# A change to a kernel

A Trainium2 kernel in raw Bass. Each change is traced through the code before it is run; then its result is given, and at the end why.

## The inputs

From the reference program:

~~~python
D_MODEL = 1024
BATCH = 1
SEQ = 512
DEPTH = 1
POOL_WINDOWS = (2, 4, 8, 16)
POOL_GROUPS = len(POOL_WINDOWS)
POOL_WIDTH = D_MODEL
POOL_GROUP = POOL_WIDTH // POOL_GROUPS
SGU_CHUNK = 128
SGU_WIDTH = D_MODEL
SGU_HEADS = 8
SGU_HEAD_DIM = SGU_WIDTH // SGU_HEADS
N_BRANCHES = 2
IN_WIDTH = POOL_WIDTH + 2 * SGU_WIDTH + N_BRANCHES * D_MODEL
D_FF = 2816
CONV_WIDTH = 3
PLE_DIM = 256
EPS = 1e-6
DEPTH_2 = 2
N_MIXERS = 2
A_HEADS = 16
A_KV_HEADS = 2
A_HEAD_DIM = 64
WINDOW = 128
BLOCK = 128
NUM_BUCKETS = 32
MAX_DISTANCE = 128
B_HEADS = 16
Q_LORA = 256
KV_LORA = 128
QK_NOPE = 64
QK_ROPE = 32
V_DIM = 64
ROPE_BASE = 10000.0
NEG = -1e30
N_A_LAYERS = (DEPTH_2 + 1) // 2
N_B_LAYERS = DEPTH_2 // 2
A_IN_COLS = (A_HEADS + 2 * A_KV_HEADS) * A_HEAD_DIM
B_IN_COLS = Q_LORA + KV_LORA + QK_ROPE
_drawn_inputs = setup_inputs
def setup_inputs(seed=0):
    out = dict(first_inputs(seed))
    for name, value in second_inputs(seed + 1).items():
        if name != "x":
            out[name + "_2"] = value
    return out
def setup_inputs(seed=0):
    import zlib
    import numpy as np
    out = dict(_drawn_inputs(seed))
    spreads = {}
    factors = {'sgu_norm': 8.0,
     'b_spatial': 3.188,
     'conv_b': 3.411,
     'ple_norm': 6.614,
     'a_q_gain_2': 6.822,
     'a_k_gain_2': 6.367,
     'a_sinks_2': 3.137,
     'b_q_norm_2': 8.0,
     'b_kv_norm_2': 5.158,
     'b_q_gain_2': 8.0,
     'b_k_gain_2': 7.998}
    for name, (base, spread) in spreads.items():
        noise = np.random.default_rng([zlib.crc32(name.encode()), seed]).standard_normal(out[name].shape)
        drawn = base * np.exp(spread * noise) if base else spread * noise
        out[name] = __import__('jax').numpy.asarray(drawn.astype(out[name].dtype))
    for name, factor in factors.items():
        out[name] = (out[name] * factor).astype(out[name].dtype)
    return out
~~~

## The kernel

This version passes the check below. Parts that the changes do not touch are left out, as marked.

~~~python
import math
from contextlib import ExitStack
import numpy as np
import concourse.bass as bass
from concourse import mybir
F32 = mybir.dt.float32
F32R = mybir.dt.float32r
BF16 = mybir.dt.bfloat16
I32 = mybir.dt.int32
ALU = mybir.AluOpType
ACT = mybir.ActivationFunctionType
AX = mybir.AxisListType
T, D, DFF = 512, 1024, 2816
EPS = 1e-6
NEG = -1e30
# ... lines 16 to 21 stand in the diff
            return n
        return min(31, 16 + int(math.log(n / 16) / math.log(8) * 16))
# ... lines 24 to 26 left out
        self.events, self.vacant, self.latest, self.final = {}, {}, {}, False
    def at(self, name):
        if name in self.events:
            return self.events[name]
        assert not self.final, name
        return None, 0
# ... lines 33 to 40 left out
    def up(self, *names, free=None):
        self.n += self.step
        event = (self.sem, self.n)
        if not self.table.final:
            for name in names:
                assert name not in self.table.events, name
                self.table.events[name] = event
            for name in free if isinstance(free, list) else [free] if free else []:
                self.table.vacant.setdefault(name, []).append(event)
        self.table.latest[self.engine] = event
        return self.sem, self.step
# ... lines 52 to 54 left out
    def wait_ge(self, sem, value):
        if value and self.known.get(sem.name, 0) < value:
            self.known[sem.name] = value
            self.e.wait_ge(sem, value)
# ... lines 59 to 63 left out
class Ring:
    def __init__(self, slots, home, before):
        self.slots, self.home, self.before = list(slots), home, before
        self.holder, self.i = [None] * len(slots), -1
    def take(self, name):
        assert name not in self.home, name
        self.i = (self.i + 1) % len(self.slots)
        self.home[name], self.before[name] = self.slots[self.i], self.holder[self.i]
        self.holder[self.i] = name
        return name
    def part(self, k):
        other = Ring(self.slots[-k:], self.home, self.before)
        other.holder = self.holder[-k:]
        self.slots, self.holder, self.i = self.slots[:-k], self.holder[:-k], -1
        return other
    def join(self, other):
        self.slots, self.holder = self.slots + other.slots, self.holder + other.holder
PARS = [("mix_norm", 8), ("pool_scale", 8), ("sgu_norm", 8), ("ffn_norm", 8), ("ple_norm", 8), ("final_norm", 8),
        ("ffn_norm1_2", 16), ("mix_norm_2", 16), ("ffn_norm2_2", 16), ("b_q_norm_2", 2), ("b_kv_norm_2", 1)]
def flat(ap):
# ... lines 84 to 87 left out
    return ap.rearrange(" ".join(names) + " -> (" + " ".join(names) + ")")
def weight_tiles(a):
    tiles = []
    def square(src, k, c0, w=256):
# ... lines 92 to 98 stand in the diff
                tiles.append((tag + "b", (h, j), square(wb, 8, off + 128 * c0 + 256 * j)))
            for i in range(4):
                if (tag, h) == ("s3", 2):
                    half, k0 = i // 2, c0 + n // 2 * (i % 2)
                    tiles.append((tag + "d", (h, i), [(0, n // 2, 512, wd[128 * k0:128 * (k0 + n // 2),
                                                                          512 * half:512 * half + 512])]))
                else:
                    tiles.append((tag + "d", (h, i), [(0, n, 256, wd[128 * c0:128 * (c0 + n), 256 * i:256 * i + 256])]))
# ... lines 107 to 115 left out
        tiles.append(("wa", i, square(a["w_branch_a"][0], 8, 256 * i)))
    for i in range(4):
        c0, k0 = 2048 + 512 * (i // 2), 512 * (i % 2)
# ... lines 119 to 123 left out
        tiles.append(("wb", i, square(a["w_branch_b"][0], 8, 256 * i)))
# ... lines 125 to 143 left out
    for i in range(2):
        for half in range(2):
            tiles.append(("bo", (i, half), [(0, 4, 512, a["b_w_out_2"][0][512 * i:512 * i + 512,
# ... lines 147 to 157 stand in the diff
        steps.append(step)
    def load():
        if now["load"] < NW:
            do("load", now["load"])
            now["load"] += 1
    def split():
        if now["split"] < NW:
            do("split", now["split"], now["low"])
            now["split"] += 1
    def next_tile(name, i, ahead=2):
# ... lines 168 to 177 stand in the diff
    def extra(n):
        for _ in range(n):
            if extras:
                extras.pop(0)()
    def hkeys():
# ... lines 183 to 185 left out
    def dense(names, n, K, src, vi=0, base=0, kw=0, scaled=False, wide=False, ring=None, frees=None):
        ready = hkeys() if src == "H" else pkeys()
        for b in names if wide else ():
            (ring or banks).take(b)
        if wide:
            do("dense_wide", names, n, vi, K, src, ready, base, kw)
            return
        for c, b in enumerate(names):
            (ring or banks).take(b)
            do("dense", b, n, vi, K, src, ready, base, kw + c, frees)
            norm_step()
        if scaled:
            scale(names)
# ... lines 199 to 202 left out
    def pair_p(q, kind, src, key):
        pv[q] += 1
        do("pair", q, pv[q], kind, src, key, pfree[q])
    def p_free(name, slots):
        do("mark", name)
        for q in slots:
            pfree[q] = (name, "pe")
    def h_new(name):
        do("h_read", name)
        now["h"] = name
    def h_pair(c, gname, base=0):
        do("h_pair", now["h"], c, xv[c], gname, base)
    def stats(c, nver):
        if c:
            tmps.take(("t_sq", nver, c))
        do("stats", nver, c, xv[c])
# ... lines 219 to 224 stand in the diff
        def first():
            banks.take(("b_cols", nver))
            tmps.take(("t_diag", nver))
            do("norm_cols", nver)
        def second():
            banks.take(("b_spread", nver))
            do("norm_spread", nver, R)
            now["R"] = nver
        todo[:] = [lambda: None] * (steps_at[1] + 1)
        todo[steps_at[0]], todo[steps_at[1]] = first, second
# ... lines 235 to 259 left out
    def ffn(tag, kind, nver=None, after=None, after_base=0, mid=None):
        for h, (c0, n) in enumerate(THIRDS):
# ... lines 262 to 265 left out
            for j in range(n // 2):
# ... lines 267 to 294 left out
                for c in range(2):
# ... lines 296 to 300 left out
                    if kind == "conv":
                        u = tmps.take(("t_b", tag, h, j, c))
                        do("conv", bb[c], u, 22 + c0 + 2 * j + c)
                        do("glu_conv", t, u)
                    else:
# ... lines 306 to 313 stand in the diff
                    mid()
                nd = next_tile(tag + "d", (h, i))
                if last:
                    out_rows(i, nd, n // 2, base)
                    continue
# ... lines 319 to 331 stand in the diff
    def out_rows(i, n, K, base):
        half, part = i // 2, i % 2
        for b in range(4):
            if part == 0:
                banks.take(("b_out", half, b))
            do("out_product", half, b, n, K, part, pkeys(), base + K * part)
            if part:
                do("out_add", half, b)
        do("used", n)
# ... lines 341 to 375 left out
    zeds.slots, zeds.holder = zeds.slots + [3], zeds.holder + [None]
# ... lines 377 to 396 left out
    zeds.slots, zeds.holder = zeds.slots[:1], zeds.holder[:1]
    tmps.join(zeds)
    def gate_tile(tag, i, ring=None):
        n = next_tile(tag, i)
        dense([(tag, i, c) for c in range(2)], n, 8, "H", ring=ring)
        do("used", n)
    held = banks.part(4)
# ... lines 404 to 430 left out
    banks.i = -1
# ... lines 432 to 444 left out
    for half in range(2):
# ... lines 446 to 449 left out
        for half in range(2):
# ... lines 451 to 491 left out
        extras.append(lambda h=h: do("fill", h))
# ... lines 493 to 551 left out
        extras.append(lambda ch=ch: do("bias_compare", ch))
# ... lines 553 to 567 left out
    now["low"] = "dve"
    p_free("a_done", range(16))
    extras.append(lambda: do("trig"))
# ... lines 571 to 585 stand in the diff
    held = {}
    def run(n):
        for j, c in units[:n]:
            base = bases[j % len(bases)]
# ... lines 590 to 604 left out
def attend_a_order(steps, banks, tmps, next_tile, norm_step, hkeys, pv, xv, h_new, h_pair, stats, add_x, do, dense):
    do("a_begin")
    n_kv = next_tile("akv", 0)
    for half in range(2):
# ... lines 609 to 618 left out
    def q_product(u, ring=None):
# ... lines 620 to 625 left out
            do("used", tile[g])
# ... lines 627 to 642 left out
    def values(h):
        slot = 4 + 2 * (h % 2)
        if h % 2 == 0:
            summed.take(("a_o", h // 2))
        do("a_values", h, [("p", slot + m, pv[slot + m]) for m in range(2)])
# ... lines 648 to 663 left out
    banks.i = banks.holder.index(("a_kt", 1))
# ... lines 665 to 671 left out
    for i in range(16 + LV):
# ... lines 673 to 702 left out
        if i == 11:
            h_new("s1")
# ... lines 705 to 711 stand in the diff
        banks.take(("b_c", i))
        (third if i < 2 else tmps).take(("t_bc", i))
        do("b_latent", i, n, hkeys())
# ... lines 715 to 730 left out
    def unit(g, u, ring=None):
# ... lines 732 to 737 left out
            do("used", tile[g // 2])
# ... lines 739 to 745 left out
    def out_unit(i, c):
        if c % 4 == 0:
            tile["out"] = next_tile("bo", (i, c // 4), 1)
        b = ("bo", i, c)
# ... lines 750 to 757 stand in the diff
    for u in (2, 3):
        unit(0, u)
# ... lines 760 to 788 left out
    for i in range(16 + LV):
# ... lines 790 to 797 left out
        for part in range(3) if i < 16 else ():
# ... lines 799 to 832 left out
            do("b_norm", g, 0, 16)
            do("b_scale", g)
# ... lines 835 to 840 stand in the diff
    for c in range(8):
        out_unit(1, c)
# ... lines 843 to 846 left out
def build(nc, a, out, ctx):
# ... lines 848 to 851 left out
    at, maybe = table.at, table.maybe
    def signal(engine, name, step=1):
# ... lines 854 to 859 stand in the diff
    Ph, Pl = sb("Ph", [128, 16, T], F32R), sb("Pl", [128, 16, T], F32R)
    M = sb("M", [128, 8, T])
    RAW = sb("RAW", [128, 2, 2048])
    Wh, Wl = sb("Wh", [128, 3, 2048], F32R), sb("Wl", [128, 3, 2048], F32R)
    NT = 4
    TMP = sb("TMP", [128, NT, 528])
    Z = sb("Z", [128, 2048])
    WS = sb("WS", [128, 2, T], F32R)
# ... lines 868 to 894 left out
    bank_full = signal("pe", "s_bank_full")
# ... lines 896 to 902 stand in the diff
        return ap.bitcast(F32)
# ... lines 904 to 910 stand in the diff
        return table.vacant[before[name]] if table.final else []
    def gone(name):
        return [at((name, e)) for e in ("pe", "act", "dve", "pool")]
    col, rows = {}, 0
    for name, n in PARS:
        col[name] = rows
# ... lines 917 to 923 left out
    def gain_of(name, c, base_):
        return gg[:, c:c + 1] if name is None else gain(name, c, base_)
    def mflat(a0, a1):
        return M[:, a0:a1, :].rearrange("p a b -> p (a b)")
    SQ = TMP[:, NT - 1, 16:528]
    SQ2 = Z[:, 512:1024]
    RVIEW = {"R0": ropt[:, :, :].rearrange("p a b -> p (a b)"), "RF": M[:, 6, :], "RP": Z[:, 1024:1536]}
    norm_R = {s[1]: s[2] for s in steps if s[0] == "norm_spread"}
# ... lines 932 to 953 left out
    SEG = [(0, 128), (128, 384), (384, 640), (640, 896)]
    TURNED = [((0, 0), (0, 1), (1, 1), (1, 2)), ((2, 2), (2, 3), (3, 3))]
    SPAN = [(0, 0, 0, 256, 0), (1, 0, 256, 256, 128), (2, 1, 0, 256, 256), (3, 1, 256, 128, 384)]
# ... lines 957 to 975 left out
    QK = [[(Hh[:, 4 + 2 * x + e, :], Hl[:, 4 + 2 * x + e, :]) for e in range(2)] for x in range(2)]
    PT = [[[pflat(W, 1536 + 1280 * y + z0, 1536 + 1280 * y + z1) for W in (Ph, Pl)]
# ... lines 978 to 989 left out
    def table_of(e, s):
# ... lines 991 to 1002 stand in the diff
        z = size(n)
# ... lines 1004 to 1009 stand in the diff
            mm(o, ll, rh, start=start, stop=False)
            mm(o, lh, rl, start=False, stop=False)
            return mm(o, lh, rh, start=False, stop=stop)
        def vacant(name):
            for event in vacated(name):
                pe.wait_ge(*event)
            return bank(name)
        def four(o, src, part=128):
# ... lines 1018 to 1028 left out
        for kind, *s in steps:
# ... lines 1030 to 1074 left out
            elif kind == "dense_wide":
                names, n, vi, K, src, keys, base, c0 = s
                wh, wl = weights(n, vi)
                xh, xl = act_pair(src)
                pe.wait_ge(*at(("w_lo", n)))
                for k0, k1 in ((0, K - 2), (K - 2, K)):
                    for c, b in enumerate(names):
                        o = vacant(b)
                        cc = slice(128 * (c0 + c), 128 * (c0 + c) + 128)
                        for k in range(k0, k1):
                            pe.wait_ge(*at(keys[base + k]))
                            ins = mm3(o, wh[:, k, cc], wl[:, k, cc], xh[:, base + k, :], xl[:, base + k, :], k == 0,
# ... lines 1087 to 1092 stand in the diff
                pe.wait_ge(*at(("w_lo", n)))
                o = vacant(b)
# ... lines 1095 to 1098 left out
                ins.then_inc(*bank_full.up(b))
# ... lines 1100 to 1360 left out
    def act_program(act):
        run = act.e.activation
        def vacant(name):
            for event in vacated(name):
                act.wait_ge(*event)
            return tmp(name)
        def all_gone(name):
            for event in gone(name):
                act.wait_ge(*event)
        for kind, *s in steps:
            if kind == "mark":
                table.alias((s[0], "act"), "act")
            elif kind == "split":
# ... lines 1374 to 1382 stand in the diff
                act.wait_ge(*at("ident"))
                run(sm[:, 13:14], ident[:, 0:1], ACT.Copy)
            elif kind == "x_in":
                c, = s
                if c % 2:
                    act.wait_ge(*at(("b_xin", c)))
                    run(X[:, c, :], bank(("b_xin", c)), ACT.Copy).then_inc(*act_out.up(("x", 0, c), free=("b_xin", c)))
            elif kind == "h_pair":
                ver, c, xver, gname, base = s
                act.wait_ge(*at(("x", xver, c)))
                act.wait_ge(*at("gains" if ver == "mix" else "par_turned"))
# ... lines 1394 to 1501 left out
            elif kind == "gelu":
                t, key = s
                act.wait_ge(*at(key))
                run(tmp(t), tmp(t), ACT.Gelu).then_inc(*act_out.up(("gelu", t)))
            elif kind == "ple":
# ... lines 1507 to 1510 left out
                run(M[:, c, :], bank(("ple", c)), ACT.Copy).then_inc(*act_out.up(("ple_m", c), free=("ple", c)))
            elif kind == "gate_x":
                cc, b, t, _ = s
                act.wait_ge(*at(("scaled", b)))
                run(vacant(t), bank(b), ACT.Sigmoid).then_inc(*act_out.up(("sigmoid", t), free=b))
# ... lines 1516 to 1522 stand in the diff
                act.wait_ge(*at("angle"))
                run(rope[:, 4, :], rope[:, 2, :], ACT.Sin).then_inc(*act_out.up("sine"))
                act.wait_ge(*at("coangle"))
                run(rope[:, 5, :], rope[:, 3, :], ACT.Sin).then_inc(*act_out.up("cosine"))
# ... lines 1527 to 1678 left out
    def dve_program(dve):
        tt, ts, stt, copy, reduce = (dve.e.tensor_tensor, dve.e.tensor_scalar, dve.e.scalar_tensor_tensor,
                                     dve.e.tensor_copy, dve.e.tensor_reduce)
        rsqrts = []
        def vacant(name):
            for event in vacated(name):
                dve.wait_ge(*event)
            return tmp(name)
        def all_gone(name):
            for event in gone(name):
                dve.wait_ge(*event)
        def rsqrt(dst, src, n, name, free=None):
# ... lines 1691 to 1716 left out
        def low_of(name, q, ver, src, hi, free):
            dve.wait_ge(*at(hi))
            tt(Pl[:, q, :], src, f(Ph[:, q, :]), ALU.subtract).then_inc(*pair_lo.up(("p", q, ver), free=free))
        for kind, *s in steps:
            if kind == "mark":
                table.alias((s[0], "dve"), "dve")
            elif kind == "split":
                n, low = s
# ... lines 1725 to 1734 stand in the diff
            elif kind == "params":
                o = bank(("b_par",))
# ... lines 1737 to 1739 left out
                ins.then_inc(*dve_out.up("par_turned", free=("b_par",)))
            elif kind == "x_in":
                c, = s
                if c % 2 == 0:
                    dve.wait_ge(*at(("b_xin", c)))
                    copy(X[:, c, :], bank(("b_xin", c))).then_inc(*x_new.up(("x", 0, c), free=("b_xin", c)))
            elif kind == "h_pair":
                ver, c, xver, gname, base = s
# ... lines 1748 to 2258 left out
    def pool_program(pool):
        memset, select, tt = pool.e.memset, pool.e.affine_select, pool.e.tensor_tensor
        for kind, *s in steps:
            if kind == "mark":
                table.alias((s[0], "pool"), "pool")
            elif kind == "consts":
# ... lines 2265 to 2273 left out
                select(out=ident[:, :], in_=ident[:, :], compare_op=ALU.not_equal, fill=1.0, base=0, pattern=[[-1, 128]],
                       channel_multiplier=1).then_inc(*pool_out.up("ident"))
                memset(maskb[:, :], 0.0).then_inc(*pool_out.up("maskb0"))
# ... lines 2277 to 2282 left out
                memset(TMP[:, :, 0:16], 0.0).then_inc(*pool_out.up("const"))
            elif kind == "split":
                n, low = s
# ... lines 2286 to 2295 stand in the diff
                    pool.wait_ge(*at(("sq_in", nv, c)))
                    pool.wait_ge(*at(("sq", nv, c - 1)))
                    tt(SQ, SQ, tmp(("t_sq", nv, c)), ALU.add).then_inc(
                        *pool_out.up(("sq", nv, c), free=("t_sq", nv, c)))
            elif kind == "stats2":
                c, _ = s
                if c:
                    pool.wait_ge(*at(("sq2_in", c)))
                    pool.wait_ge(*at(("sq2", c - 1)))
                    tt(SQ2, SQ2, tmp(("t_sq2", c)), ALU.add).then_inc(*pool_out.up(("sq2", c), free=("t_sq2", c)))
# ... lines 2306 to 2416 left out
    def sp_program(sp):
        dma = sp.e.dma_start
        pos = flat(a["positions_2"])
        for kind, *s in steps:
# ... lines 2421 to 2505 left out
            elif kind == "out_add":
                half, b = s
                sp.wait_ge(*at(("out_rows", half, b)))
# ... lines 2509 to 2512 left out
    norms = ["mix", "f", "ple", "s0", "a", "s1", "s2", "b", "s3"]
    sq_before = dict(zip(norms, [None] + norms))
    programs = (pe_program, act_program, dve_program, pool_program, sp_program)
# ... lines 2516 to 2522 stand in the diff
        one(Engine(engine))
# ... lines 2524 to 2544 left out
~~~

## The check

Each version is built for the chip and then run in the instruction-level simulator with its race detector on. The run must end, and the outputs must be finite and agree with the reference within bounds. A version can fail by a data race, a semaphore race, a deadlock, NaN or inf, wrong values, a read of memory that it has not written, or a refusal by the build. The simulator fills memory that was never written with NaN and refuses most reads of bytes that still belong to an earlier tile. The race detector takes semaphore waits and drains, with what follows from them, as order. Queue order serves between TensorE's matmuls and transposes, except in the row-tile case below; on another engine it does not order a compute instruction's write after an earlier compute instruction's read, whatever the distance. It also counts as data races, when nothing orders them, two engines on one PSUM bank and 32-partition quadrant, reads included; two matmuls from different row tiles of one tiling mode into one bank and quadrant; and two Pool instructions in which different Q7 cores both read or both write the same 16 partitions, the cores being counted from each operand's start partition. A wait on an engine's compute instruction covers its earlier compute instructions. Most reads of SBUF or PSUM bytes last written under another tensor's name are refused, padding included.

## Change 1, to the kernel above

~~~diff
--- before.py
+++ after.py
@@ -16,6 +16,12 @@
 ROPE_HALF = 16
 LOWEST = -3.0e38
 THIRDS = ((0, 8), (8, 8), (16, 6))
+FAST = ("s2", "s3")
+MIRROR = ("s3",)
+FIRST_PLACE = 0
+PRODUCTS = {1: (0, 0, 0, "fx"), 2: (0, 1, 1, "fz"), 3: (3, 0, 2, "fy"), 4: (2, 1, 6, "fx"), 5: (1, 0, 3, "fy"),
+            6: (1, 1, 5, "fx"), 7: (2, 0, 4, "fx")}
+PIECE_DONE = {0: (1, 2), 1: (5, 6), 2: (7, 4), 3: (3,)}
 def bucket_bounds():
     def bucket(n):
         if n < 16:
@@ -92,7 +98,27 @@
         return [(0, k, w, src[:, c0:c0 + w])]
     def rows4(src, i):
         return [(0, 2, 1024, src[256 * i:256 * i + 256, :])]
+    def ffn_fast(tag, wa, wb, wd):
+        def down(h):
+            c0, n = THIRDS[h]
+            for i in range(4):
+                if (tag, h) == ("s3", 2):
+                    half, k0 = i // 2, c0 + n // 2 * (i % 2)
+                    tiles.append((tag + "d", (h, i), [(0, n // 2, 512, wd[128 * k0:128 * (k0 + n // 2),
+                                                                          512 * half:512 * half + 512])]))
+                else:
+                    tiles.append((tag + "d", (h, i), [(0, n, 256, wd[128 * c0:128 * (c0 + n), 256 * i:256 * i + 256])]))
+        for h, (c0, n) in enumerate(THIRDS):
+            for j in range(n // 2):
+                for x, w in (("a", wa), ("b", wb)):
+                    tiles.append((tag + x, (h, j), square(w, 8, 128 * c0 + 256 * j)))
+                    if h and (j, x) == (0, "a"):
+                        down(h - 1)
+        down(2)
     def ffn(tag, wa, wb, off, wd):
+        if tag in FAST:
+            ffn_fast(tag, wa, wb, wd)
+            return
         for h, (c0, n) in enumerate(THIRDS):
             for j in range(n // 2):
                 tiles.append((tag + "a", (h, j), square(wa, 8, 128 * c0 + 256 * j)))
@@ -147,11 +173,42 @@
                                                                             512 * half:512 * half + 512])]))
     ffn("s3", a["ffn2_wg_2"][1], a["ffn2_wu_2"][1], 0, a["ffn2_wd_2"][1])
     return tiles
+def is_up(tile):
+    return tile[0][:-1] in FAST and tile[0][-1] in "ab"
+def places(tiles):
+    col, held, holder, ring, i = [], [], [None] * 14, FIRST_PLACE, 0
+    for n, (name, key, _) in enumerate(tiles):
+        tag = name[:-1]
+        i = i + 1 if n and tiles[n - 1][0][:-1] == tag else 0
+        side = (i + (tag in MIRROR)) % 2
+        if tag not in FAST:
+            pieces = [(2048 * ring, 2048)]
+            ring = (ring + 1) % 3
+        elif is_up(tiles[n]):
+            pieces = [(3072 * (i % 2) + 1024 * x, 1024) for x in range(3)]
+        elif key[0] == 2:
+            pieces = [(1536 * key[1], 1536)]
+        else:
+            pieces = [(3072 * (i % 2), 2048)]
+        if tag in FAST:
+            ring = 0
+            if tag in MIRROR:
+                pieces = [(6144 - c - w, w) for c, w in pieces]
+        col.append([c for c, _ in pieces])
+        slots = [range(c // 512, (c + w) // 512) for c, w in pieces]
+        if is_up(tiles[n]):
+            slots.append(range(12 + side, 13 + side))
+        held.append([[x for j, x in enumerate(holder[s] for s in rng) if x and x not in [holder[s] for s in rng][:j]]
+                     for rng in slots])
+        for piece, rng in enumerate(slots):
+            for s in rng:
+                holder[s] = (n, piece)
+    return col, held
 def order(tiles):
     steps, home, before = [], {}, {}
     banks, tmps = Ring(range(8), home, before), Ring(range(3), home, before)
     NW = len(tiles)
-    now = {"load": 0, "split": 0, "use": 0, "low": "dve", "R": None, "h": None, "norm": None}
+    now = {"load": 0, "split": 0, "use": 0, "low": "dve", "R": None, "h": None, "norm": None, "feed": []}
     xv, pv, pfree = [0] * 8, [0] * 16, [None] * 16
     todo, extras = [], []
     def do(*step):
@@ -168,10 +225,35 @@
         n = now["use"]
         assert tiles[n][0:2] == (name, i), (tiles[n][0:2], name, i)
         now["use"] += 1
-        while now["split"] <= min(n + ahead, NW - 1):
+        while now["split"] <= min(n + ahead, NW - 1) and not is_up(tiles[now["split"]]):
             split()
             load()
         return n
+    def feed_tile(n):
+        def end():
+            do("w_fill", n, 3)
+            assert now["split"] == n
+            now["split"] += 1
+            load()
+        def plain():
+            assert now["split"] == n
+            split()
+            load()
+        if n < NW and is_up(tiles[n]):
+            now["feed"] += [lambda: do("w_sum", n)] + [lambda p=p: do("w_fill", n, p) for p in range(3)] + [end]
+        elif n < NW:
+            now["feed"].append(plain)
+    def feed(k=1):
+        for _ in range(k):
+            if now["feed"]:
+                now["feed"].pop(0)()
+    def first_fill():
+        n = now["split"]
+        assert is_up(tiles[n]) and n == now["use"]
+        feed_tile(n)
+        feed(5)
+        feed_tile(n + 1)
+        feed(2)
     def norm_step():
         if todo:
             todo.pop(0)()
@@ -219,6 +301,12 @@
     def add_x(c, bank, factor):
         xv[c] += 1
         do("add_x", c, bank, factor, xv[c])
+    def hc_chunk(tag, c, gname, base):
+        do("hc_raw", tag, c, xv[c], gname, base)
+        if c % 2:
+            do("hc_sum", tag, c // 2)
+            do("hc", tag, c // 2, 0)
+            do("hc", tag, c // 2, 1)
     def norm_begin(nver, R, steps_at=(0, 1)):
         do("mark", ("norm", nver))
         now["norm"] = nver
@@ -306,8 +394,9 @@
                         do("glu", t, bb[c])
                     pair_p(base + 2 * j + c, "tmp", t, ("glu", t))
             if h == 2:
-                h_new(tag + "_after")
+                h_new(nver if nver in FAST else tag + "_after")
                 do("mark", ("mfree", tag))
+                do("mark", ("hc_ok", nver))
             for i in range(4):
                 extra(4)
                 if mid and (h, i) == (2, 2):
@@ -319,13 +408,173 @@
                 bd = [(tag + "d", h, i, c) for c in range(2)]
                 dense(bd, nd, n, "P", base=base, wide=i == 0)
                 do("used", nd)
+                if nver in FAST and (h, i) == (2, 3):
+                    first_fill()
                 for c in range(2):
                     add_x(2 * i + c, bd[c], 1.0 if kind == "conv" else 0.5)
                     if h == 2:
-                        if after:
+                        if nver in FAST:
+                            hc_chunk(nver, 2 * i + c, after, after_base)
+                        elif after:
                             h_pair(2 * i + c, after, after_base)
                         stats(2 * i + c, nver)
             p_free(("p_free", tag, h), range(base, base + 8))
+    def ffn_fast(tag, nver=None, after=None, after_base=0):
+        n0, place = now["use"], {}
+        norm = now["norm"]
+        ups = [(h, j, x) for h, (_, n) in enumerate(THIRDS) for j in range(n // 2) for x in "ab"]
+        tmps.join(Ring((4, 5, 6), home, before))
+        xs, ys = banks.part(2), banks.part(2)
+        def take_up():
+            n = now["use"]
+            h, j, x = ups.pop(0)
+            assert tiles[n][0:2] == (tag + x, (h, j)), (tiles[n], tag, h, j, x)
+            place[n], place[h, j, x] = (h, j, x), n
+            now["use"] += 1
+            return n
+        def prod(n, i, r0=0, r1=4):
+            ring = {1: xs, 2: banks, 5: ys}.get(i)
+            if ring and r0 == 0:
+                ring.take((PRODUCTS[i][3], n))
+            do("prod", n, i, r0, r1, tag)
+        def cp(n, k):
+            if k == 1:
+                for m in (1, 0) if len(place) // 2 // 3 % 2 else (0, 1):
+                    tmps.take(("t_f", n, m))
+            do("cp", n, k, tag)
+        def post(n, m):
+            h, j, x = place[n]
+            if x == "a":
+                do("silu_f", n, m)
+                return
+            na = place[h, j, "a"]
+            t = ("t_f", na, m)
+            do("glu_f", na, n, m)
+            pair_p(2 * j + m, "tmp", t, ("glu", t))
+        def scaled(n, m):
+            do("rm", n, m, norm)
+        def period(n, prev):
+            feed_tile(n + 1)
+            prod(n, 1)
+            prod(n, 2)
+            feed(2)
+            cp(n, 1)
+            prod(prev, 4)
+            do("c11", n)
+            feed()
+            prod(n, 6)
+            do("c21", prev, norm)
+            feed()
+            cp(n, 2)
+            prod(prev, 3)
+            scaled(prev, 1)
+            post(prev, 1)
+            prod(n, 5)
+            do("c12", prev)
+            scaled(prev, 0)
+            feed(5)
+            prod(n, 7)
+            cp(n, 3)
+            do("c22", n)
+            post(prev, 0)
+            extra(2)
+        def down(h, i):
+            n, K = now["use"], THIRDS[h][1]
+            assert tiles[n][0:2] == (tag + "d", (h, i))
+            now["use"] += 1
+            extra(4)
+            feed_tile(n + 1)
+            if (tag, h) == ("s3", 2):
+                feed(5)
+                if i == 1:
+                    for b in range(4):
+                        x_turn(1, b)
+                out_rows(i, n, K // 2, 0)
+                return
+            bd = [(tag + "d", h, i, c) for c in range(2)]
+            dense(bd, n, K, "P", base=0, wide=i == 0)
+            do("used", n)
+            feed(5)
+            if h == 2 and i == 3 and nver in FAST:
+                feed_tile(n + 2)
+                feed(2)
+            for c in range(2):
+                add_x(2 * i + c, bd[c], 0.5)
+                if h == 2:
+                    if nver in FAST:
+                        hc_chunk(nver, 2 * i + c, after, after_base)
+                    else:
+                        h_pair(2 * i + c, after, after_base)
+                    stats(2 * i + c, nver)
+        a, b = take_up(), take_up()
+        begun = ((a, 1), (a, 2), (a, 5), (b, 1), (b, 2))
+        for n, i in begun:
+            prod(n, i, 0, 3)
+        feed(5)
+        for n, i in begun:
+            prod(n, i, 3, 4)
+        cp(a, 1)
+        cp(b, 1)
+        do("c11", a)
+        do("c11", b)
+        prod(a, 6)
+        norm_step()
+        prod(b, 5)
+        cp(a, 2)
+        feed_tile(b + 1)
+        feed(2)
+        prod(a, 7)
+        cp(a, 3)
+        do("c22", a)
+        prod(b, 6)
+        cp(b, 2)
+        prod(a, 4)
+        norm_step()
+        feed()
+        do("c21", a, norm)
+        prod(b, 7)
+        cp(b, 3)
+        do("c22", b)
+        prod(a, 3)
+        feed()
+        do("c12", a)
+        scaled(a, 1)
+        scaled(a, 0)
+        post(a, 1)
+        feed(5)
+        post(a, 0)
+        prev = b
+        while ups:
+            n = take_up()
+            h, j, x = place[n]
+            if (tag, h, j, x) == ("s3", 2, 1, "a"):
+                for bb in range(4):
+                    x_turn(0, bb)
+            period(n, prev)
+            prev = n
+            if h and (j, x) == (0, "a"):
+                for i in range(4):
+                    down(h - 1, i)
+                p_free(("p_free", tag, h - 1), range(8))
+        prod(prev, 4)
+        do("c21", prev, norm)
+        prod(prev, 3)
+        scaled(prev, 1)
+        post(prev, 1)
+        do("c12", prev)
+        scaled(prev, 0)
+        post(prev, 0)
+        h_new(nver if nver in FAST else tag + "_after")
+        do("mark", ("mfree", tag))
+        do("mark", ("hc_ok", nver))
+        tmps.slots, tmps.holder = tmps.slots[:3], tmps.holder[:3]
+        tmps.i = -1
+        banks.join(xs)
+        banks.join(ys)
+        banks.i = -1
+        for i in range(4):
+            down(2, i)
+        p_free(("p_free", tag, 2), range(8))
     def x_turn(half, b):
         banks.take(("b_xt", half, b))
         do("x_turn", half, b, xv[4 * half:4 * half + 4])
@@ -571,15 +820,15 @@
     extras.append(lambda: do("tables"))
     norm_begin("s1", "RF")
     ffn("s1", "glu", "s2", "ffn_norm1_2", 8)
-    norm_begin("s2", "RF")
-    ffn("s2", "glu", "b", "mix_norm_2", 8)
+    norm_begin("s2", "RF", (0, 1))
+    ffn_fast("s2", "b", "mix_norm_2", 8)
     norm_begin_rows("b")
     now["low"] = "pool"
-    attend_b_order(banks, tmps, next_tile, norm_step, hkeys, h_new, h_pair, stats, add_x, do)
+    attend_b_order(banks, tmps, next_tile, norm_step, hkeys, h_new, hc_chunk, first_fill, stats, add_x, do)
     now["low"] = "dve"
     p_free("b_done", range(16))
-    norm_begin("s3", "RF", (0, 2))
-    ffn("s3", "glu")
+    norm_begin("s3", "RF", (0, 1))
+    ffn_fast("s3")
     return steps, home, before
 def out_partial(name, src, bases, keys, ring, next_tile, norm_step, add_x, do, after=None, sums=None, late=8):
     units = [(j, c) for j in range(4) for c in range(8)]
@@ -705,7 +954,7 @@
     for ring in (scored, turned, summed):
         banks.join(ring)
     out_units(32)
-def attend_b_order(banks, tmps, next_tile, norm_step, hkeys, h_new, h_pair, stats, add_x, do):
+def attend_b_order(banks, tmps, next_tile, norm_step, hkeys, h_new, hc_chunk, first_fill, stats, add_x, do):
     do("b_begin")
     third = tmps.part(2)
     def latent(i, n):
@@ -750,8 +999,10 @@
         banks.take(b)
         do("b_out", b, tile["out"], i, c)
         add_x(c, b, 1.0)
+        if (i, c) == (1, 4):
+            first_fill()
         if i:
-            h_pair(c, "ffn_norm2_2", 8)
+            hc_chunk("s3", c, "ffn_norm2_2", 8)
             stats(c, "s3")
         if c % 4 == 3:
             do("used", tile["out"])
@@ -835,6 +1086,7 @@
         if i >= LO:
             out_unit(0, i - LO)
     h_new("s3")
+    do("mark", ("hc_ok", "s3"))
     for ring in (scored, turned, summed):
         banks.join(ring)
     tmps.join(third)
@@ -854,6 +1106,7 @@
         return Signal(table, engine, ctx.enter_context(nc.semaphore(name)), step)
     tiles = weight_tiles(a)
     NW = len(tiles)
+    col_w, held = places(tiles)
     steps, home, before = order(tiles)
     X = sb("X", [128, 8, T])
     Hh, Hl = sb("Hh", [128, 8, T], F32R), sb("Hl", [128, 8, T], F32R)
@@ -896,7 +1149,7 @@
     w_hi, pair_hi, act_out = signal("act", "s_w_hi"), signal("act", "s_pair_hi"), signal("act", "s_act_out")
     w_lo, pair_lo, dve_out = signal("dve", "s_w_lo"), signal("dve", "s_pair_lo"), signal("dve", "s_dve_out")
     x_new = signal("dve", "s_x_new")
-    w_lo_pool, pool_out = signal("pool", "s_w_lo_pool"), signal("pool", "s_pool_out")
+    w_lo_pool, pool_out, w_sum = signal("pool", "s_w_lo_pool"), signal("pool", "s_pool_out"), signal("pool", "s_w_sum")
     landed = {n: signal("dma", "d_" + n, 16) for n in (
         "x0", "x1", "par0", "par", "sm", "pos", "pos2", "rb", "ws", "p", "fill", "bw", "out", "bias0", "bias1", "raw0", "raw1")}
     def f(ap):
@@ -904,7 +1157,8 @@
     def bank(name):
         return BANK[home[name]][:, :]
     def tmp(name):
-        return TMP[:, home[name], 16:528]
+        i = home[name]
+        return TMP[:, i, 16:528] if i < 4 else Z[:, 512 * (i - 3):512 * (i - 2)]
     def vacated(name):
         if before[name] is None:
             return []
@@ -991,12 +1245,55 @@
         return TAB[:, e, s, :].rearrange("p (n d) -> p n d", n=4)
     def x_rows(half, b):
         i = 4 * half + b
-        return Z[:, 0:512] if i == 7 else M[:, 7 if i == 6 else i, :]
+        return Z[:, 0:512] if i == 7 else M[:, (2, 3, 4, 5, 0, 1, 7)[i], :]
+    def wflat(W, x, y):
+        return W[:, :, :].rearrange("p a b -> p (a b)")[:, x:y]
     def weights(n, vi):
         o, k, w, _ = tiles[n][2][vi]
-        return tuple(W[:, n % 3, o:o + k * w].rearrange("p (k w) -> p k w", k=k) for W in (Wh, Wl))
+        o += col_w[n][0]
+        return tuple(wflat(W, o, o + k * w).rearrange("p (k w) -> p k w", k=k) for W in (Wh, Wl))
     def kr_pack(n):
-        return Wl[:, n % 3, 1280:1792].rearrange("p (k w) -> p k w", k=8)
+        o = col_w[n][0]
+        return wflat(Wl, o + 1280, o + 1792).rearrange("p (k w) -> p k w", k=8)
+    def released(n, piece):
+        return [event for m, part in held[n][piece] for event in (
+            [("prod", m, i) for i in PIECE_DONE[part]] if is_up(tiles[m]) else [("used", m)])]
+    def up_side(n):
+        m = n
+        while m and tiles[m - 1][0][:-1] == tiles[n][0][:-1]:
+            m -= 1
+        return (n - m + (tiles[n][0][:-1] in MIRROR)) % 2
+    def up_piece(n, piece):
+        if piece < 3:
+            return tuple(wflat(W, col_w[n][piece], col_w[n][piece] + 1024) for W in (Wh, Wl))
+        return (Hh[:, 7, :], Hl[:, 7, :]) if up_side(n) else (WS[:, 0, :], WS[:, 1, :])
+    def up_before(n):
+        m = n - 1
+        while m and tiles[m][0][:-1] == tiles[n][0][:-1] and not is_up(tiles[m]):
+            m -= 1
+        return m if tiles[m][0][:-1] == tiles[n][0][:-1] else None
+    def raw_blocks(n):
+        return RAW[:, n % 2, :].rearrange("p (r j i m) -> p r j i m", r=4, j=2, i=2)
+    def up_source(n, piece):
+        if piece == 1:
+            return NS
+        v = raw_blocks(n)
+        return v[:, :, 1, 0, :] if piece == 3 else v[:, :, :, piece // 2, :].rearrange("p r j m -> p j r m")
+    def shaped(ap, piece):
+        if piece == 1:
+            return ap
+        if piece == 3:
+            return ap.rearrange("p (r m) -> p r m", r=4)
+        return ap.rearrange("p (j r m) -> p j r m", j=2, r=4)
+    NS = mflat(0, 2)
+    HB = [Z[:, 0:2048], mflat(2, 6)]
+    def hb(r, i0, i1):
+        return HB[r % 2][:, 256 * i0:256 * i1]
+    def hc_at(tag, r):
+        if r < 2:
+            return tuple(W[:, :, :].rearrange("p a b -> p (a b)")[:, 1792 * r:1792 * r + 1792] for W in (Hh, Hl))
+        s = ((12, 8) if tag == "s1" else (8, 12))[r - 2]
+        return tuple(W[:, :, :].rearrange("p a b -> p (a b)")[:, 512 * s:512 * s + 1792] for W in (Ph, Pl))
     def size(n):
         return max(o + k * w for o, k, w, _ in tiles[n][2])
     def halves(n):
@@ -1004,6 +1301,14 @@
         return (0, z // 2), (z // 2, z)
     def act_pair(src):
         return (Ph, Pl) if src == "P" else (Hh, Hl)
+    def t_sums(eng, tt, out_, tag, r):
+        eng.wait_ge(*at(("hc_raw", tag, 2 * r + 1)))
+        tt(hb(r, 3, 4), hb(r, 7, 8), hb(r, 0, 1), ALU.subtract).then_inc(*out_.up(("hc_sum", tag, r, 0)))
+        tt(hb(r, 4, 5), hb(r, 2, 3), hb(r, 7, 8), ALU.subtract).then_inc(*out_.up())
+        eng.wait_ge(*at(("hc_sum", tag, r, 0)))
+        tt(hb(r, 5, 6), hb(r, 2, 3), hb(r, 3, 4), ALU.subtract).then_inc(*out_.up(("hc_t2", tag, r)))
+        eng.wait_ge(*at(("hc_t2", tag, r)))
+        tt(hb(r, 6, 7), hb(r, 1, 2), hb(r, 5, 6), ALU.subtract).then_inc(*out_.up(("hc_sum", tag, r, 1)))
     def pe_program(pe):
         mm, turn = pe.e.matmul, pe.e.transpose
         def mm3(o, lh, ll, rh, rl, start, stop):
@@ -1087,6 +1392,27 @@
                                       k == K - 1)
                         if k1 == K:
                             ins.then_inc(*bank_full.up(b))
+            elif kind == "prod":
+                n, i, r0, r1, tag = s
+                piece, part, x, region = PRODUCTS[i]
+                name = (region, n)
+                begins = i in (1, 2, 5)
+                o = (vacant(name) if begins and r0 == 0 else bank(name))[:, 0:256]
+                pe.wait_ge(*at(("w_lo", n, piece)))
+                if i == 6 or i == 7 or i == 4:
+                    pe.wait_ge(*at(("cp", n, {6: 1, 7: 2, 4: 3}[i])))
+                elif i == 3:
+                    pe.wait_ge(*at(("c22", n)))
+                wh, wl = (w[:, 512 * part:512 * part + 512] for w in up_piece(n, piece))
+                for r in range(r0, r1):
+                    pe.wait_ge(*at(("hc_lo", tag, r, int(x > 3))))
+                    xh, xl = (w[:, 256 * x:256 * x + 256] for w in hc_at(tag, r))
+                    rr = slice(128 * r, 128 * r + 128)
+                    mm(o, wl[:, rr], xh, start=begins and r == 0, stop=False, skip_group_check=True)
+                    mm(o, wh[:, rr], xl, start=False, stop=False, skip_group_check=True)
+                    ins = mm(o, wh[:, rr], xh, start=False, stop=r == 3, skip_group_check=True)
+                if r1 == 4:
+                    ins.then_inc(*bank_full.up(("prod", n, i)))
             elif kind == "dense_wpool":
                 b, n, g, c, keys = s
                 wh, wl = weights(n, 0)
@@ -1374,9 +1700,55 @@
                 n, _ = s
                 for i, (x, y) in enumerate(halves(n)):
                     act.wait_ge(*at(("raw", n)))
-                    if n > 2:
-                        act.wait_ge(*at(("used", n - 3)))
-                    run(Wh[:, n % 3, x:y], RAW[:, n % 2, x:y], ACT.Copy).then_inc(*w_hi.up(("w_hi", n, i)))
+                    for event in released(n, 0):
+                        act.wait_ge(*at(event))
+                    o = col_w[n][0]
+                    run(wflat(Wh, o + x, o + y), RAW[:, n % 2, x:y], ACT.Copy).then_inc(*w_hi.up(("w_hi", n, i)))
+            elif kind == "w_fill":
+                n, piece = s
+                act.wait_ge(*at(("sum", n, piece) if piece else ("raw", n)))
+                for event in released(n, piece):
+                    act.wait_ge(*at(event))
+                if piece == 3:
+                    act.wait_ge(*at(("h_read", tiles[n][0][:-1])))
+                    all_gone(("hc_ok", tiles[n][0][:-1]))
+                run(shaped(up_piece(n, piece)[0], piece), up_source(n, piece), ACT.Copy).then_inc(
+                    *w_hi.up(("w_hi", n, piece)))
+            elif kind == "hc_raw":
+                tag, c, xver, gname, base = s
+                r = c // 2
+                act.wait_ge(*at(("x", xver, c)))
+                act.wait_ge(*at("par_turned"))
+                all_gone(("hc_ok", tag))
+                if r > 1:
+                    act.wait_ge(*at(("hc_lo", tag, r - 2, 1)))
+                blocks = hb(r, 0, 8).rearrange("p (b t) -> p b t", t=256)
+                run(blocks[:, 1:3, :] if c % 2 else blocks[:, 0:8:7, :], X[:, c, :].rearrange("p (b t) -> p b t", t=256),
+                    ACT.Copy, scale=gain_of(gname, c, base)).then_inc(*act_out.up(("hc_raw", tag, c), ("x_h", xver, c)))
+            elif kind == "hc":
+                tag, r, part = s
+                z0, z1 = (1024, 1792) if part else (0, 1024)
+                act.wait_ge(*at(("h_read", tag)))
+                act.wait_ge(*at(("hc_raw", tag, 2 * r + 1)))
+                act.wait_ge(*at(("hc_sum", tag, r, part)))
+                run(hc_at(tag, r)[0][:, z0:z1], HB[r % 2][:, z0:z1], ACT.Copy).then_inc(*pair_hi.up(("hc_hi", tag, r, part)))
+            elif kind == "cp":
+                n, k, tag = s
+                m = int(k == 3)
+                act.wait_ge(*at(("prod", n, {1: 1, 2: 6, 3: 7}[k])))
+                t = tmp(("t_f", n, m))
+                if k != 2:
+                    vacant(("t_f", n, m))
+                    if home["t_f", n, m] > 3:
+                        act.wait_ge(*at(("hc_lo", tag, 2, 1)))
+                z = 0 if k == 1 else 256
+                run(t[:, z:z + 256], bank(("fx", n))[:, 0:256], ACT.Copy).then_inc(*act_out.up(("cp", n, k)))
+            elif kind == "silu_f":
+                n, m = s
+                t = tmp(("t_f", n, m))
+                act.wait_ge(*at(("rm", n, m)))
+                act.wait_ge(*at(("c21", n)))
+                run(t, t, ACT.Silu).then_inc(*act_out.up(("silu_f", n, m)))
             elif kind == "gains_load":
                 act.e.dma_start(stage[0:8, 0:128], flat(a["mix_norm"]).rearrange("(c p) -> c p", p=128)).then_inc(
                     *landed["par0"].up("par0"))
@@ -1516,7 +1888,9 @@
             elif kind == "x_turn":
                 half, b, _ = s
                 act.wait_ge(*at(("b_xt", half, b)))
-                all_gone("b_done")
+                act.wait_ge(*at(("hc_lo", "s3", 3, 1)))
+                if half:
+                    all_gone(("mfree", "s3"))
                 run(x_rows(half, b), bank(("b_xt", half, b)), ACT.Copy).then_inc(
                     *act_out.up(("x_rows", half, b), free=("b_xt", half, b)))
             elif kind == "trig":
@@ -1725,10 +2099,57 @@
                 if low == "dve":
                     for i, (x, y) in enumerate(halves(n)):
                         dve.wait_ge(*at(("w_hi", n, i)))
-                        if n > 2:
-                            dve.wait_ge(*at(("used", n - 3)))
-                        tt(Wl[:, n % 3, x:y], RAW[:, n % 2, x:y], f(Wh[:, n % 3, x:y]), ALU.subtract).then_inc(
+                        o = col_w[n][0]
+                        tt(wflat(Wl, o + x, o + y), RAW[:, n % 2, x:y], f(wflat(Wh, o + x, o + y)), ALU.subtract).then_inc(
                             *w_lo.up(*([("w_lo", n)] if i else [])))
+            elif kind == "w_fill":
+                n, piece = s
+                wh, wl = up_piece(n, piece)
+                dve.wait_ge(*at(("w_hi", n, piece)))
+                tt(shaped(wl, piece), up_source(n, piece), f(shaped(wh, piece)), ALU.subtract).then_inc(
+                    *w_lo.up(("w_lo", n, piece), *([("w_lo", n)] if piece == 3 else [])))
+            elif kind == "hc_sum":
+                tag, r = s
+                if r == 3:
+                    t_sums(dve, tt, dve_out, tag, r)
+            elif kind == "hc":
+                tag, r, part = s
+                z0, z1 = (1024, 1792) if part else (0, 1024)
+                hi, lo_ = hc_at(tag, r)
+                dve.wait_ge(*at(("hc_hi", tag, r, part)))
+                tt(lo_[:, z0:z1], HB[r % 2][:, z0:z1], f(hi[:, z0:z1]), ALU.subtract).then_inc(
+                    *pair_lo.up(("hc_lo", tag, r, part)))
+            elif kind == "c11":
+                n, = s
+                t = tmp(("t_f", n, 0))[:, 0:256]
+                dve.wait_ge(*at(("cp", n, 1)))
+                dve.wait_ge(*at(("prod", n, 2)))
+                tt(t, bank(("fz", n))[:, 0:256], t, ALU.add).then_inc(*dve_out.up(("c11", n), free=("fz", n)))
+            elif kind == "c22":
+                n, = s
+                t = tmp(("t_f", n, 1))[:, 256:512]
+                dve.wait_ge(*at(("cp", n, 3)))
+                dve.wait_ge(*at(("prod", n, 5)))
+                tt(t, bank(("fy", n))[:, 0:256], t, ALU.add).then_inc(*dve_out.up(("c22", n)))
+            elif kind == "c12":
+                n, = s
+                t = tmp(("t_f", n, 0))[:, 256:512]
+                dve.wait_ge(*at(("cp", n, 2)))
+                dve.wait_ge(*at(("prod", n, 3)))
+                tt(t, bank(("fy", n))[:, 0:256], t, ALU.add).then_inc(*dve_out.up(("c12", n), free=("fy", n)))
+            elif kind == "c21":
+                n, nv = s
+                dve.wait_ge(*at(("prod", n, 4)))
+                dve.wait_ge(*at(("R", nv)))
+                tt(tmp(("t_f", n, 1))[:, 0:256], bank(("fx", n))[:, 0:256], RVIEW[norm_R[nv]][:, 0:256], ALU.mult).then_inc(
+                    *dve_out.up(("c21", n), free=("fx", n)))
+            elif kind == "glu_f":
+                na, nb, m = s
+                ta, tb = tmp(("t_f", na, m)), tmp(("t_f", nb, m))
+                dve.wait_ge(*at(("silu_f", na, m)))
+                dve.wait_ge(*at(("rm", nb, m)))
+                dve.wait_ge(*at(("c21", nb)))
+                tt(ta, ta, tb, ALU.mult).then_inc(*dve_out.up(("glu", ("t_f", na, m)), free=("t_f", nb, m)))
             elif kind == "gains":
                 dve.wait_ge(*at(("b_gains",)))
                 copy(P0[:, 0:8], bank(("b_gains",))[:, 0:8]).then_inc(*dve_out.up("gains", free=("b_gains",)))
@@ -2286,10 +2707,36 @@
                 if low == "pool":
                     for i, (x, y) in enumerate(halves(n)):
                         pool.wait_ge(*at(("w_hi", n, i)))
-                        if n > 2:
-                            pool.wait_ge(*at(("used", n - 3)))
-                        tt(Wl[:, n % 3, x:y], RAW[:, n % 2, x:y], f(Wh[:, n % 3, x:y]), ALU.subtract).then_inc(
+                        o = col_w[n][0]
+                        tt(wflat(Wl, o + x, o + y), RAW[:, n % 2, x:y], f(wflat(Wh, o + x, o + y)), ALU.subtract).then_inc(
                             *w_lo_pool.up(*([("w_lo", n)] if i else [])))
+            elif kind == "w_sum":
+                n, = s
+                v = raw_blocks(n)
+                a11, a12, a21, a22 = v[:, :, 0, 0, :], v[:, :, 1, 0, :], v[:, :, 0, 1, :], v[:, :, 1, 1, :]
+                n1, n2 = (NS[:, z:z + 512].rearrange("p (r m) -> p r m", r=4) for z in (0, 512))
+                pool.wait_ge(*at(("raw", n)))
+                for event in gone(("hc_ok", tiles[n][0][:-1])):
+                    pool.wait_ge(*event)
+                if up_before(n) is not None:
+                    pool.wait_ge(*at(("w_lo", up_before(n), 1)))
+                tt(n1, a21, a22, ALU.add).then_inc(*w_sum.up(("sum", n, 0)))
+                pool.wait_ge(*at(("sum", n, 0)))
+                tt(n2, n1, a11, ALU.subtract).then_inc(*w_sum.up(("sum", n, 1)))
+                tt(a21, a11, a21, ALU.subtract).then_inc(*w_sum.up(("sum", n, 2)))
+                pool.wait_ge(*at(("sum", n, 1)))
+                pool.wait_ge(*at(("w_lo", n, 0)))
+                tt(a12, a12, n2, ALU.subtract).then_inc(*w_sum.up(("sum", n, 3)))
+            elif kind == "hc_sum":
+                tag, r = s
+                if r < 3:
+                    t_sums(pool, tt, pool_out, tag, r)
+            elif kind == "rm":
+                n, m, nv = s
+                t, z = tmp(("t_f", n, m)), 256 * m
+                pool.wait_ge(*at(("c22", n) if m else ("c12", n)))
+                pool.wait_ge(*at(("R", nv)))
+                tt(t[:, z:512], t[:, z:512], RVIEW[norm_R[nv]][:, z:512], ALU.mult).then_inc(*pool_out.up(("rm", n, m)))
             elif kind == "stats":
                 nv, c, _ = s
                 if c and nv != "mix":
@@ -2516,7 +2963,7 @@
     for one in programs:
         one(Engine(Still()))
     table.final = True
-    for s in (bank_full, w_hi, pair_hi, act_out, w_lo, pair_lo, dve_out, x_new, w_lo_pool, pool_out, *landed.values()):
+    for s in (bank_full, w_hi, pair_hi, act_out, w_lo, pair_lo, dve_out, x_new, w_lo_pool, pool_out, w_sum, *landed.values()):
         s.n = 0
     table.latest.clear()
     for one, engine in zip(programs, (nc.tensor, nc.scalar, nc.vector, nc.gpsimd, nc.sync)):
~~~

### Trace

1. Hunks in order.
 - Constants: `FAST`, `MIRROR`, `PRODUCTS`, `PIECE_DONE`.
 - `weight_tiles`: for s2 and s3, the down tiles of third h-1 follow the tile (h,0,a).
 - `places`: columns of Wh/Wl per tile, and who held them.
 - `next_tile`, `feed_tile`, `first_fill`: splitting in pieces.
 - `hc_chunk`: s2/s3 activations as seven 256-column blocks in Hh/Hl and P slots 8 to 15.
 - `ffn_fast`: seven products per up tile; banks xs (2), ys (2) and four others; tmps grow by slots 4, 5, 6 in Z.
 - `attend_b_order`: `hc_chunk`, `first_fill`, a mark.
 - `build`: views, `w_sum` semaphore, `t_sums`.
 - PE `prod`; ACT `w_fill`, `hc_raw`, `hc`, `cp`, `silu_f`, `x_turn` waits; DVE `c11`, `c22`, `c12`, `c21`, `glu_f`; Pool `w_sum`, `rm`.

2. Is the algebra right? RAW splits as k=2r+j, i=column half, so a21 is j=0, i=1. Sums: n1=a21+a22, n2=n1-a11, a21 becomes a11-a21, a12 becomes a12-n2. Blocks: 3=b12-b11, 4=b22-b12, 5=b22-block 3, 6=b21-block 5. Product 4 is a22 times block 6, which carries the minus sign of the seven-product scheme. fx runs P1, P1+P6, +P7, +P4; fy runs P5, then P5+P3. c11, c12, c21 and c22 come out right, and `rm` with z=256 for m=1 avoids scaling c21 twice. Closed.

3. Does Pool overwrite RAW too early? a12 is overwritten after `at(("w_lo", n, 0))`, the DVE read of a12, which itself follows the ACT read. a21 is rewritten after the wait on sum 0. NS is rewritten after `w_lo` of piece 1 of `up_before(n)`. Closed.

4. Do PSUM readers meet PE writes? Product 6 waits cp 1, 7 waits cp 2, 4 waits cp 3, 3 waits c22, and each reader waits its product. Only the first matmul of products 1, 2 and 5 has `start`, and fx, fz and fy lie in different banks; by the Trainium skill's PSUM page a start clears bits over its own bank only. Closed.

5. Do weight columns get overwritten in use? Tile (1,0,a) is i=8 at 0..3072; d at i=10 takes 0..2048, pieces 0 and 1, whose products 1, 2, 5, 6 were issued in that period. Product 4 still reads 2048..3072. Mirroring keeps this. (2,2,b) is i=29 at 3072, so d(2,0) at 0..1536 waits on i=28. Closed.

6. Activation rows: `hc_raw` for r of 2 or 3 waits `hc_lo` of r-2, and `hc` waits both sums. Closed. Whether `out_unit(1, c)` reads P slots 8 to 15 stands in lines left out.

7. The slots of `t_f`. At entry tmps has three slots, since `tmps.slots[:3]` restores that number; the join makes six. Each `cp(n, 1)` takes two, with m order `(1, 0) if len(place) // 2 // 3 % 2 else (0, 1)`. `place` gets two entries per tile.
 - `cp(a, 1)`, `cp(b, 1)`: four entries, 2//3=0, order (0,1). Takes 0 and 1 are a's m=0 and m=1; takes 2 and 3 are b's.
 - Then `prod(a, 6)` and `norm_step()`. `norm_begin("s2", "RF", (0, 1))` put `first` at todo[0], and it runs `tmps.take(("t_diag", nver))`: take 4.
 - First loop trip, third tile c=(0,1,a): six entries, 3//3=1, order (1,0). Take 5 is c's m=1. Take 6 wraps round the six slots to that of take 0, so `before[("t_f", c, 0)]` is `("t_f", a, 0)`.
 The starting index of the ring does not matter, as this is cyclic.

8. When is a's m=0 slot freed? `glu_f` frees only `("t_f", nb, m)`. The a-side tile is read by `pair_p(2 * j + m, "tmp", t, ("glu", t))`, so it cannot be free before `("glu", ("t_f", a, 0))`. That is issued by `post(b, 0)`, the end of `period(c, b)`. It waits `rm(b, 0)`, which waits `c12(b)`, which waits `prod(b, 3)`.

9. Was `prod(b, 3)` issued in the prologue? The prologue issues a: 1, 2, 5, 6, 7, 4, 3 and b: 1, 2, 5, 6, 7. b's 4 and 3 are left to the first period. PE order there: c1, c2, b4, c6, b3, c5, c7.

10. Does `cp(c, 1)` really wait on that slot? On ACT, `if k != 2: vacant(("t_f", n, m))` with m=0 for k=1 waits every event of `table.vacant[before[name]]`. So `cp(c, 1)` waits for the release of a's m=0. PE holds c6 at `at(("cp", n, 1))`, and b3 stands behind c6 in PE's stream. The cycle:
 - `cp(c,1)` waits for a0's release;
 - a0's release needs `glu` of (a,0), needing `rm(b,0)`, `c12(b)`, `prod(b,3)`;
 - `prod(b,3)` stands behind `prod(c,6)`, which waits for `cp(c,1)`.
 Could b3 pass c6? The Trainium skill's TensorE page says only weight loads are pulled ahead; matmuls stay in program order. ACT also stands at `cp(c,1)`, ahead of the ACT work of `post(b, 0)`. Nothing breaks the cycle.

11. Could another ring or an earlier `t_diag` change the count? Only `norm_step` pops todo. Before s2's first `norm_step` in `ffn_fast`, neither `first_fill` nor the five begun products calls it. `extra(2)` falls at the end of the period, after the takes. Slot 3 cannot be in the ring, because `SQ` is `TMP[:, NT - 1]`. The count stands.

12. Other places, briefly. `x_turn(0, b)` comes after down(1), so X rows are final; half 1 waits mfree. Z slots above 3 wait `hc_lo` of row 2. `t_f` writes by `c21` follow `prod(n,4)`, which follows cp 3. No other fault met.

13. Weighing: the arithmetic, PSUM order and weight columns hold. The slot cycle in the first period of s2 holds on every schedule, since it follows from fixed queue order and semaphores, and it comes before any output is written. The forecast is that the engines will stop waiting on each other at the third up tile of s2.

Verdict before the run: it deadlocks (chance of passing: 7 in 100).

### Result

The version deadlocked.

~~~text
DeadlockException: Deadlock detected!
simulate(): machine quiescent with 43 timeline(s) still parked — deadlock:
  core 0 I-17405: parked on SemWait { wait: SyncWait { sync_type: semaphore, id: 105, ant_name: Some("s_pair_lo"), wait_mode: sem_ge_imm, wait_value: Some(226), wait_reg: None }, receive_overhead_ns: 8 }
  core 0 I-21991: parked on SemWait { wait: SyncWait { sync_type: semaphore, id: 103, ant_name: Some("s_act_out"), wait_mode: sem_ge_imm, wait_value: Some(325), wait_reg: None }, receive_overhead_ns: 11 }
  core 0 I-24266: parked on SemWait { wait: SyncWait { sync_type: semaphore, id: 106, ant_name: Some("s_dve_out"), wait_mode: sem_ge_imm, wait_value: Some(698), wait_reg: None }, receive_overhead_ns: 35 }
  core 0 I-25640: parked on SemWait { wait: SyncWait { sync_type: semaphore, id: 104, ant_name: Some("s_w_lo"), wait_mode: sem_ge_imm, wait_value: Some(298), wait_reg: None }, receive_overhead_ns: 0 }
  core 0 I-9045: parked on SemWait { wait: SyncWait { sync_type: semaphore, id: 103, ant_name: Some("s_act_out"), wait_mode: sem_ge_imm, wait_value: Some(325), wait_reg: None }, receive_overhead_ns: 29 }
[cut]
~~~

## Trying a fix

Steps 7 to 10 found it. Likely, `s_pair_lo` 226 is ACT's slot wait in `cp(c, 1)`; `s_act_out` 325 parks PE and DVE; `s_dve_out` 698 is Pool's `c12(b)`. The repair must take `t_diag` before the first `t_f`, in a `TMP` slot, hence `tmps.i = -1`.

~~~diff
--- before.py
+++ after.py
@@ -425,4 +425,5 @@
         ups = [(h, j, x) for h, (_, n) in enumerate(THIRDS) for j in range(n // 2) for x in "ab"]
         tmps.join(Ring((4, 5, 6), home, before))
+        tmps.i = -1
         xs, ys = banks.part(2), banks.part(2)
         def take_up():
@@ -514,4 +515,5 @@
         for n, i in begun:
             prod(n, i, 3, 4)
+        norm_step()
         cp(a, 1)
         cp(b, 1)
@@ -519,5 +521,4 @@
         do("c11", b)
         prod(a, 6)
-        norm_step()
         prod(b, 5)
         cp(a, 2)
~~~

Now `t_diag`, a, b and c's m=1 fill the six slots. Then c's m=0 follows `t_diag`, which the second `norm_step()` should have released, and the fourth tile follows a, released a period earlier. The restart keeps `t_diag` out of Z, which row 2 of `hc_raw` uses. The new risk is a wait of `norm_cols` in left-out lines; a race further on, hidden until now, weighs more. The run more likely passes than not. Chance of passing: 72 in 100.

The patched version passed the check.

The pass confirms that no wait of the run closes a cycle, in s2 or s3; the patched version was not run on a chip. The patch cures the fault: c's m=0 slot no longer follows a's. In the step list `norm_cols` now stands ahead of both `c11`. The "must take" above is false: a slot of the diagonal's own would also break this cycle, since a, b and c's takes then fill the six slots exactly. That `norm_step()` frees `t_diag` is a guess at left-out lines; `tmps.i = -1` was not tested alone.

## Why change 1 failed

The rule comes from the code: a wait for a slot never ends when the slot's release needs an instruction that stands, in some queue, behind that wait or behind an instruction held up by it. Before the change s2 used `ffn`, whose printed lines put no product of a later tile ahead of one that an earlier tile still needs.

A chip would hang too: the Trainium skill's TensorE page keeps matmuls in program order and ScalarE strict FIFO.

The trace in hindsight. Steps 7 to 10 decided it, and their ring count recomputes.

Step 5: "Product 4 still reads 2048..3072" is false. `PRODUCTS[4]` is piece 2, part 1, so it reads 2560..3072; product 7 reads 2048..2560.

Step 7: "since `tmps.slots[:3]` restores that number" is false for s2. That line runs at the end of `ffn_fast`; three slots on first entry rests on left-out lines about `zeds`, and the result fits it.

Step 11: "Slot 3 cannot be in the ring, because `SQ`" is a false reason: `zeds.slots + [3]` does put slot 3 in a ring, and `zeds.slots[:1]` drops it.

Step 6 left P slots 8 to 15 open; the pass of the patched version settles that for the checker.

To carry over. When a change lets several tiles overlap in one slot ring, count every take in issue order, one-off takes such as a norm's diagonal included. Then check, for each retaken slot, that nothing its release needs stands, in any engine queue, behind the instruction that waits for the slot or behind one held up by that wait.
